# A change to a kernel

A Trainium2 kernel in Tile. Each change is traced through the code before it is run; then its result is given, and at the end why.

## The inputs

From the reference program:

~~~python
D_MODEL = 1024
BATCH = 1
SEQ = 256
DEPTH = 2
GRID_W = 64
CTX_LEN = 256
EPS = 1e-6
NEG_INF = -1e30
N_MOD = 6
D_FF = 4 * D_MODEL
ROPE_BASE = 10000.0
HY_WIDTH = D_MODEL // 2
HY_SHORT = 3
HY_EMB = 33
HY_BANDS = (HY_EMB - 1) // 2
HY_HIDDEN = 64
HY_TARGET = 1e-2
HY_FAST_PCT = 0.3
HY_SLOW_PCT = 1.5
HY_MIN_DECAY = -math.log(HY_TARGET) / HY_SLOW_PCT
HY_MAX_DECAY = -math.log(HY_TARGET) / HY_FAST_PCT
ATT_HEADS = 8
ATT_KV_HEADS = 2
ATT_GROUP = ATT_HEADS // ATT_KV_HEADS
HEAD_DIM = 64
ATT_WIDTH = ATT_HEADS * HEAD_DIM
KV_WIDTH = ATT_KV_HEADS * HEAD_DIM
WINDOW = 128
BLOCK = 128
EV_IN = 3 * HY_WIDTH + ATT_WIDTH + 2 * KV_WIDTH
EV_OUT = HY_WIDTH + ATT_WIDTH
RET_HEADS = 4
RET_DK = D_MODEL // RET_HEADS
RET_DV = 2 * RET_DK
RET_CHUNK = 128
RET_QK = RET_HEADS * RET_DK
RET_V = RET_HEADS * RET_DV
OD_IN = 2 * RET_QK + 3 * RET_V
OD_OUT = RET_V
N_EVEN = (DEPTH + 1) // 2
N_ODD = DEPTH // 2
kernel_name = 'hybrid_hyena_swa_retention_dit'
~~~

The reference program's inputs, by name, type and shape:

~~~text
x: float32 [1, 256, 1024]
c: float32 [1, 1024]
ctx: float32 [1, 256, 1024]
c_ctx: float32 [1024]
ada_w: float32 [2, 1024, 6144]
ada_b: float32 [2, 6144]
norm_mix_g: float32 [2, 1024]
norm_mlp_g: float32 [2, 1024]
mlp_w1: float32 [2, 1024, 4096]
mlp_w2: float32 [2, 4096, 1024]
ev_w_in: float32 [1, 1024, 2304]
ev_w_out: float32 [1, 1024, 1024]
hy_conv_w: float32 [1, 3, 1536]
hy_conv_b: float32 [1, 1536]
hy_w1: float32 [1, 33, 64]
hy_b1: float32 [1, 64]
hy_w2: float32 [1, 64, 64]
hy_b2: float32 [1, 64]
hy_w3: float32 [1, 64, 1024]
hy_freq: float32 [1, 64]
hy_decay: float32 [1, 2, 512]
hy_bias: float32 [1, 512]
attn_sink: float32 [1, 8]
od_w_in: float32 [1, 1024, 8192]
od_w_out: float32 [1, 2048, 1024]
ret_log_rate: float32 [1, 2, 4]
final_g: float32 [1024]
~~~

## The kernel

This version passes the check below. Parts that the changes do not touch are left out, as marked.

~~~python
import math
import numpy as np
import concourse.bass as bass
import concourse.tile as tile
from concourse import mybir
F32 = mybir.dt.float32
F32R = mybir.dt.float32r
BF16 = mybir.dt.bfloat16
AF = mybir.ActivationFunctionType
ALU = mybir.AluOpType
AX = mybir.AxisListType
P = 128
D = 1024
KT = 8
SEQ = 256
TOK = 512
D_FF = 4096
EPS = 1e-6
GRID_W = 64
HY = 512
NFREQ = 256
NEG = -1e30
TWO_PI = 2.0 * math.pi
MAGIC = 1.5 * 2.0**23
RET_HEADS = 4
PRIO = 400
NORM_PRIO = 700
START_PRIO = 2000
T2_MLP, T2_EVEN, T2_ODD = 8, 8, 6
EVEN_MORE = 1
SH_A, SC_A, G_A, SH_M, SC_M, G_M = range(6)
PAR = {}
# ... lines 33 to 40 left out
N_PAR = _n
CST = {}
# ... lines 43 to 46 left out
N_CST = _n
def unit_list():
    u = []
    def a(name, kts, c0):
        u.append((name, tuple(kts), tuple(range(c0, c0 + 128))))
    def b(name, cols, js=range(4)):
        for j in js:
            u.append((name, (2 * j, 2 * j + 1), tuple(cols)))
    def mlp(layer):
        def w1(g):
            if g == 0:
                b(f"w1_{layer}", range(512))
            for m in range(4 if g == 0 else 0, 8):
                a(f"w1_{layer}", range(8), g * 1024 + m * 128)
        def w2(g):
            for m in range(8):
                a(f"w2_{layer}", range(8 * g, 8 * g + 8), m * 128)
# ... lines 64 to 69 left out
    def qcols(t):
        return [*range(iq + 64 * t, iq + 64 * t + 64), *range(iq + 64 * (4 + t), iq + 64 * (4 + t) + 64)]
    b("ev_in", [*range(ik, ik + 128), *range(iv, iv + 128), *qcols(0), *qcols(1)])
    for t in (2, 3):
        u.append(("ev_in", tuple(range(8)), tuple(qcols(t))))
    for i in range(4):
        a("ev_in", range(8), 512 + 128 * i)
# ... lines 77 to 91 left out
    mlp(1)
    return u
def od_out_units(u, hd):
    for mp in range(4):
        u.append(("od_out", tuple(range(4 * hd, 4 * hd + 4)), tuple(range(256 * mp, 256 * mp + 256))))
class Build:
    def __init__(self, tc, I, out, dbg=None):
        self.tc, self.nc, self.I, self.out, self.dbg = tc, tc.nc, I, out, dbg
        nc = self.nc
        self.V, self.S, self.G, self.PE = nc.vector, nc.scalar, nc.gpsimd, nc.tensor
        self.queue = []
        self.n_units = len(unit_list())
        self.unit_made = 0
    def dump(self, name, ap):
        if self.dbg is not None and name in self.dbg:
            self.nc.sync.dma_start(self.dbg[name], ap)
    def mm(self, o, lhsT, rhs, start, stop):
        return self.PE.matmul(o, lhsT=lhsT, rhs=rhs, start=start, stop=stop)
    def mm3(self, o, lhs, rhs, first, last):
        (lh, ll), (rh, rl) = lhs, rhs
        self.mm(o, lh, rh, first, False)
        self.mm(o, lh, rl, False, False)
        self.last_mm = self.mm(o, ll, rh, False, last).ins
    def tt(self, o, a, b, op, eng=None):
        (eng or self.V).tensor_tensor(o, a, b, op=op)
    def lo(self, o, x, hi, eng=None):
        self.tt(o, x, hi.bitcast(F32), ALU.subtract, eng)
    def psm(self):
        return self.ps.tile([P, 512], F32, tag="m", name="psm", bufs=3)
    def psa(self):
        return self.ps.tile([P, 512], F32, tag="a", name="psa", bufs=3)
    def four(self):
        return [self.psm(), self.psm(), self.psm(), self.psa()]
    def psd(self):
        return self.ps.tile([P, 512], F32, tag="d", name="psd", bufs=1)
    def psn(self):
        return self.ps.tile([P, 512], F32, tag="n", name="psn", bufs=1)
    def t2(self, n=512):
        return self.tmp2.tile([P, n], F32, tag="t2", name="t2", bufs=self.n_t2)
    def nq(self):
        return self.tmp.tile([P, 512], F32, tag="nq", name="nq", bufs=4)
    def raw(self, src):
        t = self.wp.tile([P, 1024], F32, tag="raw", name="raw", bufs=5)
        self.last_dma = self.nc.sync.dma_start(t, src).ins
        return t
    def make_unit(self):
        with self.tc.high_priority(PRIO):
            src = self.raw(self.I["w"][self.unit_made])
            hi = self.wp.tile([P, 1024], F32R, tag="wh", name="wh", bufs=3)
            lo = self.wp.tile([P, 1024], F32R, tag="wl", name="wl", bufs=3)
            self.S.copy(hi, src)
            self.lo(lo, src, hi)
        self.unit_made += 1
        return hi, lo
    def unit(self, ahead=2):
        while len(self.queue) < ahead and self.unit_made < self.n_units:
            self.queue.append(self.make_unit())
        return self.queue.pop(0)
    def ada_mm(self, ps, kt, j, n, rhs):
        self.PE.matmul(
            ps[32 * j : 32 * j + 32, 0:n], lhsT=self.csil[:, kt, :], rhs=rhs,
            start=kt == 0, stop=kt == 7, tile_position=(0, 32 * j),
        )
    def ada_out(self, layer, ps, n, runs):
        sb = self.tmp.tile([P, n], F32, tag="ad", name="ad", bufs=1)
        self.S.copy(sb, ps[:, 0:n])
        yield 1
        nb = n // P
        ps2 = ps
        for b in range(nb):
            self.PE.transpose(ps2[:, P * b : P * b + P], sb[:, P * b : P * b + P], self.ident)
        src = ps2[:, 0:n].rearrange("p (b j x) -> p j b x", b=nb, j=4)
        for vec, kt, nk, f in runs:
            nj = nk // nb
            m = self.mod[layer][:, vec, kt : kt + nk]
            p0 = PAR[f"ada_b{layer}"][0] + 8 * vec + kt
            bias = self.par[:, p0 : p0 + nk].rearrange("p (j b) -> p j b", b=nb).unsqueeze(3).to_broadcast([P, nj, nb, 2])
            self.tt(m.rearrange("p (j b) i -> p j b i", b=nb), src[:, f // nb : f // nb + nj, :, 0:2], bias, ALU.add)
            if vec in (SC_A, SC_M):
                g0 = PAR[("mix_g" if vec == SC_A else "mlp_g") + str(layer)][0] + kt
                g = self.par[:, g0 : g0 + nk].unsqueeze(2).to_broadcast([P, nk, 2])
                self.V.scalar_tensor_tensor(m, m, 1.0, g, op0=ALU.add, op1=ALU.mult)
    def ada_first(self, fg):
        raws = []
        for c in range(4):
            if c == 2:
                self.queue.append(self.make_unit())
            raws.append(self.raw(self.I["ada0"][fg, c]))
            self.last_load = self.last_dma
        ps = self.psd() if fg % 2 == 0 else self.psa()
        for c in range(4):
            for h in range(2):
                for j in range(4):
                    self.ada_mm(ps, 2 * c + h, j, P, raws[c][:, 512 * h + P * j : 512 * h + P * j + P])
            if c < 3:
                yield 1
        for _ in self.ada_out(0, ps, P, [(SH_A, 2 * fg, 2, 0), (SC_A, 2 * fg, 2, 2)]):
            yield 1
        yield 1
    def ada(self, layer, *vecs):
        ps = self.psd()
        n = 256 * len(vecs)
        for kt in range(KT):
            raws = [self.raw(self.I["ada"][layer, v, kt]) for v in vecs]
            for j in range(4):
                c = j * n
                self.ada_mm(ps, kt, j, n, raws[c // 1024][:, c % 1024 : c % 1024 + n])
            if kt == KT - 1:
                for _ in self.ada_out(layer, ps, n, [(v, 0, 8, 8 * i) for i, v in enumerate(vecs)]):
                    pass
            yield
    def more(self, n=1):
        for _ in range(n):
            while self.adas:
                try:
                    next(self.adas[0])
                    break
                except StopIteration:
                    self.adas.pop(0)
    def all_adas(self):
        while self.adas:
            self.more()
    def square(self, kt, g):
        sq = self.nq()
        self.S.activation(sq[:, g], self.res[:, kt, g], AF.Square)
        return sq
    def sums(self, T, n):
        acc = self.nq()
        g = slice(0, T)
        first = self.square(0, g)
        for kt in range(1, n):
            sq = self.square(kt, g)
            self.tt(acc[:, g], (first if kt == 1 else acc)[:, g], sq[:, g], ALU.add)
        return acc
    def rstd(self, acc, n, g, psr):
        V = self.V
        N = g.stop - g.start
        nt = N // P
        for kt in range(n, KT - 1):
            sq = self.square(kt, g)
            self.tt(acc[:, g], acc[:, g], sq[:, g], ALU.add)
        parts = [acc] + ([self.square(KT - 1, g)] if n < KT else [])
        rs = self.inv_sqrt(self.rstd_sums(parts, g), nt, D)
        self.across(rs, nt, psr[:, g], self.nq())
        return psr[:, g]
    def rstd_sums(self, parts, g):
        nt = (g.stop - g.start) // P
        ps = self.psa()
        for i, x in enumerate(parts):
            for t in range(nt):
                ts = slice(g.start + t * P, g.start + t * P + P)
                self.mm(ps[:, 2 * t : 2 * t + 2], x[:, ts], self.ones[:, 0:2], i == 0 and t == 0, i == len(parts) - 1 and t == nt - 1)
        return ps[:, 0 : 2 * nt].rearrange("p (t x) -> p t x", x=2)[:, :, 0]
    def across(self, rs, n, ps, dg):
        dg = dg[:, : n * P]
        self.tt(
            dg.rearrange("p (t j) -> p t j", t=n),
            self.ident.unsqueeze(1).to_broadcast([P, n, P]),
            rs.unsqueeze(2).to_broadcast([P, n, P]), ALU.mult,
        )
        self.mm(ps, self.ones, dg, True, True)
    def inv_sqrt(self, x, n, count, eps=EPS):
        V = self.V
        v, r, a = (self.small.tile([P, 4], F32, tag=f"nw{i}", name="nw")[:, :n] for i in range(3))
        self.S.activation(r, x, AF.Sqrt, bias=self.eps if eps else 0.0, scale=1.0 / count)
        V.tensor_scalar(v, x, 1.0 / count, eps, op0=ALU.mult, op1=ALU.add)
        V.reciprocal(r, r)
        V.scalar_tensor_tensor(a, r, -0.5, r, op0=ALU.mult, op1=ALU.mult)
        self.tt(a, a, v, ALU.mult)
        V.scalar_tensor_tensor(r, a, 1.5, r, op0=ALU.add, op1=ALU.mult)
        return r
    def modulated(self, layer, sh, sc, psr, h, kt, g):
        mod = self.mod[layer]
        t = self.nq()
        hi, lo = h[kt]
        parts = []
        for i in range(2):
            s = slice(max(g.start, SEQ * i), min(g.stop, SEQ * i + SEQ))
            if s.start < s.stop:
                parts.append((s, mod[:, sc, kt, i : i + 1], mod[:, sh, kt, i : i + 1]))
        for s, a, b in parts:
            r = psr[:, s.start - g.start : s.stop - g.start]
            self.V.scalar_tensor_tensor(t[:, s], self.res[:, kt, s], a, r, op0=ALU.mult, op1=ALU.mult)
            self.S.activation(hi[:, s], t[:, s], AF.Identity, bias=b)
        for s, a, b in parts:
            self.last_v = self.V.scalar_tensor_tensor(lo[:, s], t[:, s], b, hi[:, s].bitcast(F32), op0=ALU.add, op1=ALU.subtract).ins
    def norm(self, layer, sh, sc, T, h):
        acc = self.sums(T, 5)
        lat, ctx = slice(0, SEQ), slice(SEQ, TOK)
        with self.tc.high_priority(NORM_PRIO):
            both = self.psn()
            psr = self.rstd(acc, 5, lat, both)
            mod = lambda r, kt, g: self.modulated(layer, sh, sc, r, h, kt, g)
            for kt in range(4):
                mod(psr, kt, lat)
            if T == TOK:
                psc = self.rstd(acc, 5, ctx, both)
                mod(psr, 4, lat)
                mod(psr, 5, lat)
                for kt in range(6):
                    mod(psc, kt, ctx)
                    if kt < 2:
                        mod(psr, 6 + kt, lat)
                mod(psc, 6, ctx)
                mod(psc, 7, ctx)
            else:
                for kt in range(4, 8):
                    mod(psr, kt, lat)
    def split(self, pool, tag, src, n):
        hi = pool.tile([P, n], F32R, tag=tag, name="hi")
        lo = pool.tile([P, n], F32R, tag=tag, name="lo")
        self.S.copy(hi, src)
        self.lo(lo, src, hi)
        return hi, lo
    def add_res(self, ps, layer, vec, m, g):
        for i in range(2):
            s = slice(max(g.start, SEQ * i), min(g.stop, SEQ * i + SEQ))
            if s.start < s.stop:
                r = self.res[:, m, s]
                self.V.scalar_tensor_tensor(r, ps[:, s], self.mod[layer][:, vec, m, i : i + 1], r, op0=ALU.mult, op1=ALU.add)
    def proj_split(self, h, T, lag=2):
        pss = self.four()
        us = {}
        def part(j, g, first, last):
            if j not in us:
                us[j] = self.unit()
            wh, wl = us[j]
            for x in range(2):
                kt = 2 * j + x
                for m in range(4):
                    c = x * 512 + m * 128
                    self.mm3(
                        pss[m][:, g], (wh[:, c : c + 128], wl[:, c : c + 128]), (h[kt][0][:, g], h[kt][1][:, g]),
                        first and x == 0, last and x == 1,
                    )
# ... lines 327 to 335 left out
        return pss
    def proj_k(self, h, pss, kts, first, last, u=None, x0=0, ms=range(4)):
        wh, wl = u or self.unit()
        for x, kt in enumerate(kts):
            for m in ms:
                c = (x + x0) * 512 + m * 128
                self.mm3(pss[m], (wh[:, c : c + 128], wl[:, c : c + 128]), h[kt], first and x == 0, last and x == len(kts) - 1)
    def proj_a(self, h, T, ps=None, u=None, g=None, first=True, last=True):
        ps = self.psm() if ps is None else ps
        wh, wl = u or self.unit()
        g = g or slice(0, T)
        for kt in range(8):
            c = kt * 128
            self.mm3(
                ps[:, g], (wh[:, c : c + 128], wl[:, c : c + 128]), (h[kt][0][:, g], h[kt][1][:, g]),
                first and kt == 0, last and kt == 7,
            )
        return ps
    def tail(self, h, T, layer, vec, ms):
        if T == SEQ:
            for m in ms:
                self.add_res(self.proj_a(h, T), layer, vec, m, slice(0, T))
            return
        us = [self.unit() for _ in ms]
        pss = [self.psm() for _ in ms]
        for i in range(2):
            g = slice(SEQ * i, SEQ * i + SEQ)
            for m, u, ps in zip(ms, us, pss):
                self.proj_a(h, T, ps, u, g)
                self.add_res(ps, layer, vec, m, g)
    def mlp(self, layer, T, spread=0):
        tc = self.tc
        with tc.tile_pool(name=f"mlp{layer}", bufs=1, reuse_waits="tile") as pool:
# ... lines 369 to 371 left out
            if layer == 1:
                with self.tc.issue_after(self.last_mm):
                    self.all_adas()
            hid = {}
            def evac(g, m, ps):
                if m == 0:
                    hid[g] = [
                        (pool.tile([P, 4 * T], F32R, tag="hh", name="hh", bufs=4), pool.tile([P, 4 * T], F32R, tag="hl", name="hl", bufs=4))
                        for _ in range(2)
                    ]
                hh, hl = hid[g][m // 4]
                sl = slice((m % 4) * T, (m % 4) * T + T)
                r = self.t2()
                self.S.activation(r[:, :T], ps[:, :T], AF.Relu)
                q = self.t2()
                self.tt(q[:, :T], r[:, :T], r[:, :T], ALU.mult)
                self.S.copy(hh[:, sl], q[:, :T])
                self.lo(hl[:, sl], q[:, :T], hh[:, sl])
            def w1(g):
                m0 = 0
                if g == 0:
                    for m, ps in enumerate(self.proj_split(h, T)):
                        evac(g, m, ps)
                    m0 = 4
                for m in range(m0, 8):
                    evac(g, m, self.proj_a(h, T))
                    self.more(spread)
            def w2(g):
                hs = []
                for kt in range(8):
                    hh, hl = hid[g][kt // 4]
                    sl = slice((kt % 4) * T, (kt % 4) * T + T)
                    hs.append((hh[:, sl], hl[:, sl]))
                for m in range(5 if g == 3 else 8):
                    self.add_res(self.proj_a(hs, T), layer, G_M, m, slice(0, T))
                if g == 3:
                    self.tail(hs, T, layer, G_M, (5, 6, 7))
# ... lines 409 to 413 left out
    def h_tiles(self, pool, T):
        h = []
        for i in range(2):
            hh = pool.tile([P, 4 * T], F32R, tag=f"hx{i}", name="hx")
            hl = pool.tile([P, 4 * T], F32R, tag=f"hy{i}", name="hy")
            h += [(hh[:, j * T : j * T + T], hl[:, j * T : j * T + T]) for j in range(4)]
        return h
    def sine(self, o, ps, n, par):
        V = self.V
        fr, b = par
        a = self.t2()[: 64, :n]
        k = self.t2()[: 64, :n]
        V.tensor_scalar(a, ps, b, fr, op0=ALU.add, op1=ALU.mult)
        yield
        V.tensor_scalar(k, a, 1.0 / TWO_PI, MAGIC, op0=ALU.mult, op1=ALU.add)
        yield
        V.tensor_scalar(k, k, MAGIC, None, op0=ALU.subtract)
        yield
        c1 = 6.28125
        c2 = float(np.float32(np.round((TWO_PI - c1) * 2**21) / 2**21))
        c3 = float(np.float32(TWO_PI - c1 - c2))
        for c in (c1, c2, c3):
            V.scalar_tensor_tensor(a, k, -c, a, op0=ALU.mult, op1=ALU.add)
            yield
        lim = 3.1415925
        V.tensor_scalar(a, a, lim, -lim, op0=ALU.min, op1=ALU.max)
        self.S.activation(o, a, AF.Sin)
    def filter_loads(self, pool):
        nc, I = self.nc, self.I
        self.hp = pool.tile([64, 384], F32, tag="c2", name="hyp")
        nc.sync.dma_start(self.hp, I["hyp"])
        row = pool.tile([1, 1536], F32, tag="pt", name="row")
        nc.sync.dma_start(row, I["hyrow"])
        for i in range(4):
            nc.sync.dma_start(self.res[:, 2 * i : 2 * i + 2], I["x"][:, 2 * i : 2 * i + 2])
        w3 = pool.tile([64, 1024], F32, tag="pt", name="w3")
        nc.sync.dma_start(w3, I["w3"])
        self.filter_in = w3, row
    def start(self, pool, h):
        tc, nc, V, S = self.tc, self.nc, self.V, self.S
        hp, (w3, row) = self.hp, self.filter_in
        everything = slice(0, TOK)
        engines = {mybir.EngineType.PE, mybir.EngineType.Activation, mybir.EngineType.DVE}
        b1, b2, fr = (self.par[:64, PAR["hy"][0] + i : PAR["hy"][0] + i + 1] for i in range(3))
        t0 = CST["tneg"][0]
        hid = pool.tile([64, 512], F32, tag="c2", name="hid")
        dexp = pool.tile([P, 2, 2, 512], F32, tag="zt", name="dexp")
        ht = pool.tile([P, 2, 2, 512], F32, tag="zt", name="ht")
        def steps(g, n=99):
            for _ in range(n):
                if next(g, 0) == 0:
                    break
        with tc.manual_schedule(engines=engines):
            sq = {}
            def square(kt):
                sq[kt] = self.t2()
                S.activation(sq[kt], self.res[:, kt], AF.Square)
            def add(a, b, eng=None):
                self.tt(sq[a], sq[a], sq.pop(b), ALU.add, eng)
            def table(f):
                S.activation(self.small.tile([P, 4], F32, tag="pre", name="pre")[:, 0:1], self.eps, f)
            table(AF.Silu)
            c0 = PAR["cc"][0]
            S.activation(self.csil[:, :, 0:2], self.par[:, c0 : c0 + 16].rearrange("p (k i) -> p k i", i=2), AF.Silu)
            table(AF.Sin)
            S.activation(row[:, 0:1024], row[:, 0:1024], AF.Abs)
            pm1 = self.psa()
            self.mm(pm1[:64, :256], hp[:, 0:64], hp[:, 64:320], True, True)
            square(0)
            square(1)
            dec = []
            for i in range(2):
                dec.append(self.psm())
                self.mm(dec[i], self.ones[0:1, :], row[:, 512 * i : 512 * i + 512], True, True)
            sine = self.sine(hid[:, 0:256], pm1[:64, :256], 256, (fr, b1))
            steps(sine, 6)
            square(2)
            steps(sine)
            add(0, 2)
            square(3)
            add(1, 3, self.G)
            pm2 = self.psa()
            self.mm(pm2[:64, :256], hp[:, 320:384], hid[:, 0:256], True, True)
            square(4)
            square(5)
            add(0, 4)
            add(1, 5, self.G)
            square(6)
            square(7)
            sine = self.sine(hid[:, 256:512], pm2[:64, :256], 256, (fr, b2))
            steps(sine, 2)
            add(0, 6)
            steps(sine, 2)
            add(0, 7)
            steps(sine, 2)
            add(0, 1)
            steps(sine)
            table(AF.Sqrt)
            ada = self.ada_first(0)
            steps(ada, 1)
            rs = self.rstd_sums([sq[0]], everything)
            rs = self.inv_sqrt(rs, 4, D)
            steps(ada, 1)
            psh = [self.psa(), self.psa()]
            for i in range(2):
                self.mm(psh[i], hid[:, 256:384], w3[:, 512 * i : 512 * i + 512], True, True)
            psr = self.psn()
            self.across(rs, 4, psr, self.t2())
            steps(ada, 1)
            def exps(t):
                for i in range(2):
                    S.activation(dexp[:, t, i], dec[i], AF.Exp, scale=self.cst[:, t0 + t : t0 + t + 1])
            def hts(t):
                for i in range(2):
                    self.tt(ht[:, t, i], psh[i], dexp[:, t, i], ALU.mult)
            exps(0)
            steps(ada, 1)
            exps(1)
            nxt = self.ada_first(1)
            steps(ada)
            for fg in range(4):
                ks = (2 * fg, 2 * fg + 1)
                ada = nxt
                for kt in ks:
                    self.modulated(0, SH_A, SC_A, psr, h, kt, everything)
                    if kt == 0:
                        hts(0)
                        pss = self.four()
                u = self.queue.pop(0)
                pk = lambda x, ms: self.proj_k(h, pss, ks[x : x + 1], fg == 0 and x == 0, fg == 3 and x == 1, u, x, ms)
                if fg < 3:
                    steps(ada, 1)
                pk(0, (0, 1))
                if fg < 3:
                    steps(ada, 1)
                pk(0, (2, 3))
                pk(1, (0,))
                if fg < 3:
                    steps(ada, 1)
                pk(1, (1, 2))
                if fg < 3:
                    steps(ada, 1)
                pk(1, (3,))
                if fg == 0:
                    psh = [self.psa(), self.psa()]
                    for i in range(2):
                        self.mm(psh[i], hid[:, 384:512], w3[:, 512 * i : 512 * i + 512], True, True)
                    hts(1)
                if fg < 3:
                    if fg < 2:
                        nxt = self.ada_first(fg + 2)
                    steps(ada)
        V.memset(ht[0:1, 0, 1, :], 0.0)
        self.ht = ht
        return pss
    def filter_norm(self, pool):
        nc, V, S, G = self.nc, self.V, self.S, self.G
        ht = self.ht
        acc = None
        for i in range(4):
            sq = self.t2()
            S.activation(sq, ht[:, i // 2, i % 2], AF.Square)
            if i:
                self.tt(acc, acc, sq, ALU.add, G)
            else:
                acc = sq
        rs = self.inv_sqrt(self.rstd_sums([acc], slice(0, 512)), 4, 1, 0.0)
        rn = pool.tile([P, 512], F32, tag="c2", name="rn")
        psr = self.psa()
        self.across(rs, 4, psr, self.t2())
        S.copy(rn, psr)
        bias = self.hybias = pool.tile([P, 512], F32, tag="c2", name="hybias")
        ps = self.psa()
        self.mm(ps, self.ones[0:1, :], self.filter_in[1][:, 1024:], True, True)
        S.copy(bias, ps)
        eo = self.eo = pool.tile([P, 2, 2, 512], F32, tag="zt", name="eo")
        self.tt(eo[:, 0], ht[:, :, 0], ht[:, :, 1], ALU.add)
        self.tt(eo[:, 1], ht[:, :, 0], ht[:, :, 1], ALU.subtract)
        self.rn = rn
    def filter(self, pool):
        nc, V, S = self.nc, self.V, self.S
        eo, rn, bias = self.eo, self.rn, self.hybias
        dft = self.dft_raw
        w0 = CST["wf"][0]
        self.hr = pool.tile([P, 2, 512], F32, tag="hr", name="hr")
        self.hi = pool.tile([P, 2, 512], F32, tag="hi", name="hi")
        self.hn = pool.tile([P, 512], F32, tag="hn", name="hn")
        def spec(o, tab, which, ft, real):
            ps = self.psa()
            for t in range(2):
                self.mm(ps, dft[:, tab, t, ft * 128 : ft * 128 + 128], eo[:, which, t], t == 0, t == 1)
            a = self.t2()
            self.tt(a, ps, rn, ALU.mult)
            if real:
                self.tt(a, a, bias, ALU.add)
            S.activation(o, a, AF.Copy, scale=self.cst[:, w0 + ft : w0 + ft + 1])
        for ft in range(2):
            spec(self.hr[:, ft], 0, 0, ft, True)
            spec(self.hi[:, ft], 1, 1, ft, False)
        V.memset(self.hi[0:1, 0, :], 0.0)
        spec(self.hn, 1, 0, 0, True)
        t = self.t2()
        S.copy(t[0:1, :], self.hn[0:1, :])
        S.copy(self.hn, self.hr[:, 0])
        S.copy(self.hn[0:1, :], t[0:1, :])
    def conv(self, ps, idx, u=None):
        w0, b0 = PAR["conv_w"][0], PAR["conv_b"][0]
        w = [self.par[:, w0 + 12 * j + idx : w0 + 12 * j + idx + 1] for j in range(3)]
        u = self.t2() if u is None else u
        self.S.activation(u, ps, AF.Identity, scale=w[1], bias=self.par[:, b0 + idx : b0 + idx + 1])
        pv = ps.rearrange("p (g t) -> p g t", g=2)
        uv = u.rearrange("p (g t) -> p g t", g=2)
        self.V.scalar_tensor_tensor(uv[:, :, 1:], pv[:, :, :-1], w[0], uv[:, :, 1:], op0=ALU.mult, op1=ALU.add)
        self.V.scalar_tensor_tensor(uv[:, :, :-1], pv[:, :, 1:], w[2], uv[:, :, :-1], op0=ALU.mult, op1=ALU.add)
        return u
    def rope2d(self, ps, pool):
        x = self.t2()
        self.S.copy(x, ps)
        sw = self.t2()
        lat = x[:, :SEQ]
        self.V.stream_shuffle(sw[:, :SEQ], lat, mask=[(i + 16) % 32 for i in range(32)])
        self.tt(sw[:, :SEQ], sw[:, :SEQ], self.rope[:, 1], ALU.mult)
        self.tt(lat, lat, self.rope[:, 0], ALU.mult)
        self.tt(lat, lat, sw[:, :SEQ], ALU.add)
        return self.split(pool, "c2", x, 512)
    def even(self):
        tc, nc, V, S, G, I = self.tc, self.nc, self.V, self.S, self.G, self.I
        with tc.tile_pool(name="even", bufs=1, reuse_waits="tile") as pool0:
            class Sized:
                bufs = {"c2": 10, "zt": 2, "x0": 1, "y": 4, "pt": 2}
                def tile(self, shape, dt, tag, name):
                    return pool0.tile(shape, dt, tag=tag, name=name, bufs=self.bufs.get(tag, 1))
            pool = Sized()
            self.tmp2, self.n_t2 = pool0, T2_EVEN
            self.rope = pool.tile([P, 2, SEQ], F32, tag="rope", name="rope")
            self.mask = pool.tile([P, 2, P], BF16, tag="mask", name="mask")
            self.identb = pool.tile([P, P], BF16, tag="identb", name="identb")
            self.dft_raw = pool.tile([P, 3, 2, 256], F32, tag="x0", name="dftraw")
            hy = [pool.tile([P, 2048], F32R, tag="y", name="hy") for _ in range(4)]
# ... lines 653 to 658 left out
            with tc.issue_after(self.last_load):
                nc.sync.dma_start(self.dft_raw, I["dft"])
                nc.sync.dma_start(self.rope, I["rope2"])
                mask_f = self.t2(256)
                nc.sync.dma_start(mask_f, I["mask2"])
            self.filter_norm(pool)
            self.filter(pool)
            V.tensor_copy(self.mask, mask_f.rearrange("p (a b) -> p a b", a=2))
            V.tensor_copy(self.identb, self.ident)
            pk, pv, pq0, pq1 = pss
            k = self.rope2d(pk, pool)
            q = [self.rope2d(pq0, pool)]
            vsb = self.t2()
            S.copy(vsb, pv)
            vz = [pool.tile([P, 4, P], F32R, tag=f"v{x}", name="v") for x in range(2)]
# ... lines 674 to 678 left out
            self.lo(vz[1], pvt3, vz[0])
            q.append(self.rope2d(pq1, pool))
            dft = []
            for tab in range(3):
                th = pool.tile([P, 2, 256], F32R, tag=f"dh{tab}", name="dh")
                tl = pool.tile([P, 2, 256], F32R, tag=f"dl{tab}", name="dl")
                S.copy(th, self.dft_raw[:, tab])
                self.lo(tl, self.dft_raw[:, tab], th)
                dft.append((th, tl))
            zt = [pool.tile([P, 4, 512], F32R, tag="zt", name="zt") for _ in range(2)]
            x1 = {}
            x0 = None
            def item(n):
                nonlocal x0
                if n < 2:
                    q.append(self.rope2d(self.proj_a(h, TOK), pool))
                elif n < 10:
                    i = (n - 2) // 2
# ... lines 697 to 699 left out
                    z = self.conv(self.proj_a(h, TOK), 8 + i)
                    self.tt(z, x1.pop(i), z, ALU.mult)
                    pz = self.psm()
                    for t in range(4):
# ... lines 704 to 708 left out
                else:
                    if x0 is None:
                        x0 = pool.tile([P, 4, 512], F32, tag="x0", name="x0")
                    self.conv(self.proj_a(h, TOK), n - 10, x0[:, n - 10])
            cat = [None] * 8
            heads = [self.attention(pool, t, u, k, vz, cat) for t in range(4) for u in range(2)]
            n_item = 0
            def items(n):
                nonlocal n_item
                for _ in range(n):
                    if n_item < 14:
                        item(n_item)
                        n_item += 1
                        self.more(EVEN_MORE)
            self.adas = [self.ada(0, G_A, SH_M), self.ada(0, SC_M, G_M)]
            self.qs = q
            next(heads[0])
            items(1)
            for n in range(8):
                next(heads[n])
                items(1)
                if n < 7:
                    next(heads[n + 1])
                if n % 4 != 3:
                    items(1)
                next(heads[n])
            items(14)
            S.activation(self.small.tile([P, 4], F32, tag="pre", name="pre"), self.last_sm, AF.Sqrt)
            Y = {}
            for g in range(2):
                yh = pool.tile([P, 2, 2, 512], F32R, tag="y", name="yh")
                yl = pool.tile([P, 2, 2, 512], F32R, tag="y", name="yl")
                Y[g] = (yh, yl)
                for ft in range(2):
                    fs = slice(ft * 128, ft * 128 + 128)
                    zz = []
                    for tab in range(2):
                        ps = self.psa()
                        for t in range(2):
                            self.mm3(ps, (dft[tab][0][:, t, fs], dft[tab][1][:, t, fs]), (zt[0][:, 2 * g + t], zt[1][:, 2 * g + t]), t == 0, t == 1)
                        zz.append(ps)
                    zr, zi = zz
                    hr, hi = self.hr[:, ft], self.hi[:, ft]
                    hr2 = hr if ft else self.hn
                    for ri, (a1, b1, a2, b2, op) in enumerate(((zr, hr, zi, hi, ALU.subtract), (zr, hi, zi, hr2, ALU.add))):
                        a, b = self.t2(), self.t2()
                        self.tt(a, a1, b1, ALU.mult)
                        self.tt(b, a2, b2, ALU.mult)
# ... lines 757 to 763 left out
            ch = pool.tile([P, 4, 512], F32R, tag="zt", name="ch")
            cl = pool.tile([P, 4, 512], F32R, tag="zt", name="cl")
            for ct in range(4):
                ps = self.psa()
                cs = slice(ct * P, ct * P + P)
                for g in range(2):
                    n = 0
                    for ft in range(2):
                        for ri in range(2):
# ... lines 773 to 777 left out
                            n += 1
                u = self.t2()
                self.tt(u, ps, x0[:, ct], ALU.mult)
                S.copy(ch[:, ct], u)
# ... lines 782 to 789 left out
    def attention(self, pool, t, u, k, vz, cat):
        V, S, G = self.V, self.S, self.G
# ... lines 792 to 798 left out
        mx, sm, nm, es = (self.small.tile([P, 4], F32, tag=f"at{i}", name="at") for i in range(4))
        e = []
        for x in range(3):
            ps = self.psa()
            if x < 2:
                self.mm3(ps, (qh[:, x * P : x * P + P], ql[:, x * P : x * P + P]), (kh, kl), True, False)
                kb = (1 - x) * P
                self.mm(ps[:, kb : kb + P], self.identb, self.mask[:, x], False, True)
                V.reduce_max(mx[:, x : x + 1], ps, axis=AX.X)
            else:
                for c in range(2):
                    o = SEQ + c * P
                    self.mm3(ps[:, c * SEQ : c * SEQ + SEQ], (qh[:, o : o + P], ql[:, o : o + P]), (kh[:, SEQ:], kl[:, SEQ:]), True, True)
                V.reduce_max(mx[:, 2:4], ps.rearrange("p (c k) -> p c k", c=2), axis=AX.X)
            xs = slice(x, x + 1) if x < 2 else slice(2, 4)
            V.tensor_scalar(nm[:, xs], mx[:, xs], -0.125, nsink, op0=ALU.mult, op1=ALU.min)
            p = self.t2()
            for c in range(2 if x == 2 else 1):
                cs = slice(c * SEQ, c * SEQ + SEQ) if x == 2 else slice(0, 512)
                S.activation(p[:, cs], ps[:, cs], AF.Exp, bias=nm[:, x + c : x + c + 1], scale=0.125, accum_out=sm[:, x + c : x + c + 1])
            e.append(p)
        S.activation(es, nm, AF.Exp, bias=sink, scale=1.0)
        self.tt(sm, sm, es, ALU.add)
        V.reciprocal(sm, sm)
        self.last_sm = sm
        for x in range(3):
            for c in range(2 if x == 2 else 1):
                pc = e[x][:, c * SEQ : c * SEQ + SEQ] if x == 2 else e[x]
                V.tensor_scalar(pc, pc, sm[:, x + c : x + c + 1], None, op0=ALU.mult)
        yield
        pth = pool.tile([P, 6, SEQ], F32R, tag="pt", name="pth")
        ptl = pool.tile([P, 6, SEQ], F32R, tag="pt", name="ptl")
        for x in range(3):
            p = e[x]
            pt = self.psm()
            if x < 2:
                for kt in range(4):
                    self.PE.transpose(pt[:, kt * P : kt * P + P], p[:, kt * P : kt * P + P], self.ident)
                src = pt.rearrange("p (k c) -> p k c", k=4)
                dst = slice(0, 4), slice(x * P, x * P + P)
            else:
                for c in range(2):
                    for kt in range(2):
                        self.PE.transpose(pt[:, kt * SEQ + c * P : kt * SEQ + c * P + P], p[:, c * SEQ + kt * P : c * SEQ + kt * P + P], self.ident)
                src = pt.rearrange("p (k c) -> p k c", k=2)
                dst = slice(4, 6), slice(0, SEQ)
            S.copy(pth[:, dst[0], dst[1]], src)
            self.lo(ptl[:, dst[0], dst[1]], src, pth[:, dst[0], dst[1]])
        yield
        psv = self.psn()
        vh, vl = vz
        for kt in range(4):
# ... lines 851 to 853 left out
        if u == 0:
            cat[4 + t] = tuple(pool.tile([P, 512], F32R, tag="c2", name="cat") for _ in range(2))
        hi, lo = cat[4 + t]
        S.copy(hi[rows], psv[rows])
        self.lo(lo[rows], psv[rows], hi[rows])
        yield
    def odd(self):
        tc, nc, V, S, G, I = self.tc, self.nc, self.V, self.S, self.G, self.I
        with tc.tile_pool(name="odd", bufs=1, reuse_waits="tile") as pool:
            self.tmp2, self.n_t2 = pool, T2_ODD
            h = self.h_tiles(pool, TOK)
            rope = pool.tile([P, 6, SEQ], F32, tag="rope", name="rope1")
            nc.sync.dma_start(rope, I["rope1"])
            diff = pool.tile([P, 2, 512], F32, tag="diff", name="diff")
            nc.sync.dma_start(diff, I["diff"])
            tri = pool.tile([P, 2, P], F32, tag="tri", name="tri")
            nc.sync.dma_start(tri, I["tri"])
            lg = pool.tile([P, 8], F32, tag="lg", name="lg")
            r0 = PAR["rate"][0]
            self.norm(1, SH_A, SC_A, TOK, h)
            S.activation(lg, self.par[:, r0 : r0 + 8], AF.Exp)
            V.tensor_scalar(lg, lg, -1.0, None, op0=ALU.mult)
            def rot(dst, x, c, s, sign):
                pc = self.t2().rearrange("p (a b) -> p a b", a=2)
                pn = self.t2().rearrange("p (a b) -> p a b", a=2)
                cb = rope[:, c].unsqueeze(1).to_broadcast([P, 2, SEQ])
                sb = rope[:, s].unsqueeze(1).to_broadcast([P, 2, SEQ])
                self.tt(pc, x, cb, ALU.mult)
                self.tt(pn, x, sb, ALU.mult)
                for d, sg in zip(dst, sign):
                    a, b = (ALU.subtract, ALU.add) if sg > 0 else (ALU.add, ALU.subtract)
                    self.tt(d[:, 0], pc[:, 0], pn[:, 1], a)
                    self.tt(d[:, 1], pc[:, 1], pn[:, 0], b)
            def heads_qk(hd):
                pq, pl, pc = (x.rearrange("p (a b) -> p a b", a=2) for x in self.proj_qk(h, hd == 0))
                qh = pool.tile([P, 2, 2, SEQ], F32R, tag="qh", name="qh")
                ql = pool.tile([P, 2, 2, SEQ], F32R, tag="ql", name="ql")
                k = [
                    (pool.tile([P, 2, TOK], F32R, tag=f"kh{d}", name="kh"), pool.tile([P, 2, TOK], F32R, tag=f"kl{d}", name="kl"))
                    for d in range(2)
                ]
                pair = lambda: self.t2().rearrange("p (a b) -> p a b", a=2)
                def put(hi, lo, x):
                    S.copy(hi, x)
                    self.lo(lo, x, hi)
# ... lines 899 to 911 left out
            def values():
# ... lines 913 to 921 left out
                vh = pool.tile([P, 4, 512], F32R, tag="vh", name="vh")
                vl = pool.tile([P, 4, 512], F32R, tag="vl", name="vl")
# ... lines 924 to 927 left out
            def scores(hd, q, k):
                out = []
                for d in range(2):
                    E = self.t2()
                    S.activation(E, diff[:, d], AF.Exp, scale=lg[:, 4 * d + hd : 4 * d + hd + 1])
                    ms = slice(0, P) if d == 0 else slice(384, 512)
                    self.tt(E[:, ms], E[:, ms], tri[:, d], ALU.mult)
                    pa, pb = self.psa(), self.psa()
                    if d == 0:
                        blocks = [(pa, 0, 0, (0, 256), 0), (pa, 256, 1, (128, 256), 0), (pb, 0, 2, (0, 256), 256), (pb, 256, 3, (0, 256), 128)]
                    else:
                        blocks = [(pa, 0, 0, (0, 128), 384), (pa, 128, 1, (0, 256), 256), (pb, 0, 2, (0, 256), 128), (pb, 256, 3, (0, 256), 0)]
                    sh = pool.tile([P, 896], F32R, tag=f"sh{d}", name="sh")
                    sl = pool.tile([P, 896], F32R, tag=f"sl{d}", name="sl")
                    for half in range(2):
                        s = self.t2()
                        for ps, c, kt, (q0, q1), e0 in blocks[2 * half : 2 * half + 2]:
                            n = q1 - q0
# ... lines 946 to 953 left out
                        self.lo(sl[:, hs], s[:, : hs.stop - hs.start], sh[:, hs])
                    out.append((sh, sl))
                return out
            def gates():
                sg = pool.tile([P, 2, 2, 512], F32, tag="sg", name="sg")
# ... lines 959 to 975 left out
            def outs(s, v, sg):
                for t in range(2):
                    ss = self.small.tile([P, 4], F32, tag="ss", name="ss")[:, :2]
                    pso = []
                    for d in range(2):
                        ps = self.psn() if t and d else self.psa()
                        pso.append(ps)
                        bl = place[d][t]
                        for n, (kt, c) in enumerate(bl):
                            self.mm3(ps, (s[d][0][:, c : c + P], s[d][1][:, c : c + P]), (v[0][:, kt], v[1][:, kt]), n == 0, n == len(bl) - 1)
                        junk = self.t2()
                        S.activation(junk, ps, AF.Square, accum_out=ss[:, d : d + 1])
                    r = self.inv_sqrt(ss, 2, 512)
# ... lines 989 to 991 left out
            def yt(sg):
                yh = pool.tile([P, 4, SEQ], F32R, tag="yh", name="yth", bufs=2)
                yl = pool.tile([P, 4, SEQ], F32R, tag="yl", name="ytl", bufs=2)
                for t in range(2):
                    ps = self.psa()
                    for b in range(4):
                        self.PE.transpose(ps[:, b * P : b * P + P], sg[:, 0, t, b * P : b * P + P], self.ident)
                    src = ps.rearrange("p (b c) -> p b c", b=4)
                    ts = slice(t * P, t * P + P)
                    S.copy(yh[:, :, ts], src)
                    self.lo(yl[:, :, ts], src, yh[:, :, ts])
                return yh, yl
            def od_out(y):
                for mp in range(4):
                    wh, wl = self.unit()
                    ps = self.psa()
                    for x in range(2):
                        for b in range(4):
                            c = b * 256 + x * 128
                            self.mm3(ps[:, x * SEQ : x * SEQ + SEQ], (wh[:, c : c + 128], wl[:, c : c + 128]), (y[0][:, b], y[1][:, b]), b == 0, b == 3)
                    for x in range(2):
                        m = 2 * mp + x
                        r = self.res[:, m, :SEQ]
                        V.scalar_tensor_tensor(r, ps[:, x * SEQ : x * SEQ + SEQ], self.mod[1][:, G_A, m, 0:1], r, op0=ALU.mult, op1=ALU.add)
# ... lines 1016 to 1056 left out
    def run(self, stop=None):
        tc, nc, V, S, G, I = self.tc, self.nc, self.V, self.S, self.G, self.I
        from contextlib import ExitStack
        with ExitStack() as es:
            self.keep = es.enter_context(tc.tile_pool(name="keep", bufs=1))
            self.small = es.enter_context(tc.tile_pool(name="small", bufs=2))
            self.tmp = es.enter_context(tc.tile_pool(name="tmp", bufs=1))
            self.wp = es.enter_context(tc.tile_pool(name="wp", bufs=3))
            self.ps = es.enter_context(tc.tile_pool(name="ps", bufs=4, space=bass.MemoryType.PSUM))
# ... lines 1066 to 1068 left out
            self.par = keep.tile([P, N_PAR], F32, tag="par", name="par")
            nc.sync.dma_start(self.par, I["par"])
            self.cst = keep.tile([P, N_CST], F32, tag="cst", name="cst")
            nc.sync.dma_start(self.cst, I["cst"])
            self.ident = self.cst[:, CST["ident"][0] : CST["ident"][1]]
            self.res = keep.tile([P, KT, TOK], F32, tag="res", name="res")
            self.ones = keep.tile([P, P], F32, tag="ones", name="ones")
            V.memset(self.ones, 1.0)
            self.eps = keep.tile([P, 1], F32, tag="eps", name="eps")
            V.memset(self.eps, EPS)
            self.csil = keep.tile([P, KT, 32], F32, tag="csil", name="csil")
            V.memset(self.csil, 0.0)
            self.nsink = keep.tile([P, 8], F32, tag="nsink", name="nsink")
            s0 = PAR["sink"][0]
            V.tensor_scalar(self.nsink, self.par[:, s0 : s0 + 8], -1.0, None, op0=ALU.mult)
            self.mod = [keep.tile([P, 6, KT, 2], F32, tag=f"mod{i}", name="mod") for i in range(2)]
# ... lines 1085 to 1100 left out
    def final(self):
        lat = slice(0, SEQ)
        psr = self.rstd(self.sums(SEQ, 6), 6, lat, self.psn())
        f0 = PAR["fin_g"][0]
        for kt in range(KT):
            t = self.nq()
            self.V.scalar_tensor_tensor(t[:, lat], self.res[:, kt, lat], self.par[:, f0 + kt : f0 + kt + 1], psr, op0=ALU.mult, op1=ALU.mult)
            self.nc.sync.dma_start(self.out[:, kt], t[:, lat])
# ... lines 1109 to 1111 left out
    cst = np.zeros((P, N_CST), f4)
# ... lines 1113 to 1127 left out
    tt = (np.arange(256, dtype=f4) / f4(256))[:, None]
# ... lines 1129 to 1151 left out
def arrange(a):
    f = {}
    def feat(v):
        return np.asarray(v).reshape(-1, P).T
# ... lines 1156 to 1162 left out
    def put(name, v):
        par[:, PAR[name][0] : PAR[name][1]] = v
# ... lines 1165 to 1172 left out
    put("sink", np.tile(a["attn_sink"], (P, 1)))
    put("rate", np.tile(a["ret_log_rate"][0].reshape(1, 8), (P, 1)))
# ... lines 1175 to 1205 left out
def kernel(**inputs):
# ... lines 1207 to 1210 left out
    I = {
        n: nc.dram_tensor(f"in_{n}", v.shape, mybir.dt.from_np(v.dtype), kind="ExternalInput").ap()
        for n, v in arrays.items()
    }
    out = nc.dram_tensor("out", (P, KT, SEQ), F32, kind="ExternalOutput").ap()
# ... lines 1216 to 1221 left out
~~~

## The check

Each version is built for the chip and then run in the instruction-level simulator with its race detector on. The run must end, and the outputs must be finite and agree with the reference within bounds. A version can fail by a data race, a semaphore race, a deadlock, NaN or inf, wrong values, a read of memory that it has not written, or a refusal by the build. The simulator fills memory that was never written with NaN and refuses most reads of bytes that still belong to an earlier tile. Tile gives a tile its slot at its first write; tiles of one tag take their slots in the order in which the code first writes them, while other ready work may be reordered; a deadlock over slots is found when the kernel is built.

## Change 1, to the kernel above

~~~diff
--- before.py
+++ after.py
@@ -134,14 +134,17 @@
         t = self.wp.tile([P, 1024], F32, tag="raw", name="raw", bufs=5)
         self.last_dma = self.nc.sync.dma_start(t, src).ins
         return t
-    def make_unit(self):
+    def unit_raw(self):
+        src = self.raw(self.I["w"][self.unit_made])
+        self.unit_made += 1
+        return src
+    def make_unit(self, src=None):
         with self.tc.high_priority(PRIO):
-            src = self.raw(self.I["w"][self.unit_made])
+            src = src or self.unit_raw()
             hi = self.wp.tile([P, 1024], F32R, tag="wh", name="wh", bufs=3)
             lo = self.wp.tile([P, 1024], F32R, tag="wl", name="wl", bufs=3)
             self.S.copy(hi, src)
             self.lo(lo, src, hi)
-        self.unit_made += 1
         return hi, lo
     def unit(self, ahead=2):
         while len(self.queue) < ahead and self.unit_made < self.n_units:
@@ -175,7 +178,7 @@
         raws = []
         for c in range(4):
             if c == 2:
-                self.queue.append(self.make_unit())
+                self.first_raw = self.unit_raw()
             raws.append(self.raw(self.I["ada0"][fg, c]))
             self.last_load = self.last_dma
         ps = self.psd() if fg % 2 == 0 else self.psa()
@@ -514,55 +517,53 @@
             rs = self.rstd_sums([sq[0]], everything)
             rs = self.inv_sqrt(rs, 4, D)
             steps(ada, 1)
-            psh = [self.psa(), self.psa()]
-            for i in range(2):
-                self.mm(psh[i], hid[:, 256:384], w3[:, 512 * i : 512 * i + 512], True, True)
-            psr = self.psn()
-            self.across(rs, 4, psr, self.t2())
-            steps(ada, 1)
+            def hts(t):
+                psh = [self.psa(), self.psa()]
+                for i in range(2):
+                    self.mm(psh[i], hid[:, 256 + P * t : 384 + P * t], w3[:, 512 * i : 512 * i + 512], True, True)
+                yield
+                for i in range(2):
+                    self.tt(ht[:, t, i], psh[i], dexp[:, t, i], ALU.mult)
             def exps(t):
                 for i in range(2):
                     S.activation(dexp[:, t, i], dec[i], AF.Exp, scale=self.cst[:, t0 + t : t0 + t + 1])
-            def hts(t):
-                for i in range(2):
-                    self.tt(ht[:, t, i], psh[i], dexp[:, t, i], ALU.mult)
+            turn = hts(0)
+            next(turn)
             exps(0)
             steps(ada, 1)
+            psr = self.psn()
+            self.across(rs, 4, psr, self.t2())
+            u = self.make_unit(self.first_raw)
+            steps(ada, 1)
+            nxt = self.ada_first(1)
             exps(1)
-            nxt = self.ada_first(1)
             steps(ada)
+            steps(turn)
             for fg in range(4):
                 ks = (2 * fg, 2 * fg + 1)
                 ada = nxt
                 for kt in ks:
                     self.modulated(0, SH_A, SC_A, psr, h, kt, everything)
                     if kt == 0:
-                        hts(0)
                         pss = self.four()
-                u = self.queue.pop(0)
                 pk = lambda x, ms: self.proj_k(h, pss, ks[x : x + 1], fg == 0 and x == 0, fg == 3 and x == 1, u, x, ms)
-                if fg < 3:
-                    steps(ada, 1)
                 pk(0, (0, 1))
                 if fg < 3:
-                    steps(ada, 1)
+                    steps(ada, 2)
                 pk(0, (2, 3))
-                pk(1, (0,))
                 if fg < 3:
-                    steps(ada, 1)
-                pk(1, (1, 2))
+                    v = self.make_unit(self.first_raw)
+                pk(1, (0, 1))
                 if fg < 3:
-                    steps(ada, 1)
-                pk(1, (3,))
-                if fg == 0:
-                    psh = [self.psa(), self.psa()]
-                    for i in range(2):
-                        self.mm(psh[i], hid[:, 384:512], w3[:, 512 * i : 512 * i + 512], True, True)
-                    hts(1)
-                if fg < 3:
+                    steps(ada, 2)
                     if fg < 2:
                         nxt = self.ada_first(fg + 2)
+                pk(1, (2, 3))
+                if fg < 3:
                     steps(ada)
+                    u = v
+                if fg == 0:
+                    steps(hts(1))
         V.memset(ht[0:1, 0, 1, :], 0.0)
         self.ht = ht
         return pss
~~~

### Trace

1. The hunks in order.
   - `unit_raw` is new: it loads one `raw` tile (bufs=5) and raises `unit_made`. `make_unit(src=None)` takes a loaded tile or loads one, then writes `wh` and `wl` (bufs=3).
   - `ada_first`, at c == 2, stores `self.first_raw` instead of queueing a finished unit.
   - In the prelude, `hts` becomes a generator holding its two `psa` tiles. `across`, `exps`, `make_unit`, the ada steps and the filter multiplies move.
   - In the loop, the `hts(0)` call and `queue.pop` go. `u`/`v` replace the queue, the ada steps are regrouped, and `steps(hts(1))` moves to the end of trip 0.

2. Generator counting for `ada_first`. One `next` runs the five loads and the c=0 matmuls. The second runs c=1 and the third c=2. The fourth runs c=3 (no yield there) plus `self.S.copy(sb, ps[:, 0:n])`. The fifth runs the transposes and the writes of `mod`, and the sixth ends it. In the prelude the calls are 1 (c0), 1 (c1), 1 (c2), 1 (c3 and copy), then `steps(ada)`, which finishes. So `mod` for kt 0 and 1 is written before the first `modulated`.

3. Is `self.first_raw` set before it is read? `nxt = self.ada_first(1)` runs no body, so it cannot replace the name early. The first `next` on `ada_first(0)` stores unit 0, and `u = self.make_unit(self.first_raw)` comes after three of them. In trip 0, `steps(ada, 2)` enters `ada_first(1)` and stores unit 1 before `v = self.make_unit(...)`. Trip 1 stores unit 2 and trip 2 stores unit 3.

4. Does each trip multiply with its own weights? `pk` reads `u` when called. Trip 0 uses unit 0 in all four calls, and `u = v` follows `pk(1, (2, 3))`. Trips 1, 2 and 3 use units 1, 2 and 3. At fg=3 nothing steps the old generator. `unit_made` ends at 4, so the next `unit()` loads unit 4. The old queue was also empty here, after four appends and four pops.

5. Accumulation coverage. The calls give m = 0,1 and 2,3 for x=0, then 0,1 and 2,3 for x=1, so each m gets both k tiles once per trip. The first flag holds at fg=0, x=0; the last at fg=3, x=1. Each m owns one 2 KiB bank, so one group's start cannot clear another's bits; by the Trainium skill's PSUM page that clearing reaches a bank times the written quadrants. Ada column groups use four different quadrants of their own bank. The interleaving is harmless.

6. `raw` slots. `ada_first(0)` fills five: r0, r1, U0, r2, r3. `ada_first(1)` needs all five again, so could U0, now kept longer, block it? U0's readers are the copy and `lo` in `make_unit`, placed before any `next` on `ada_first(1)`. r0 to r3 were read by matmuls in the prelude. `ada_first(2)` starts in trip 1 and needs U1, read by trip 0's `make_unit`. `ada_first(3)` in trip 2 needs U2, read in trip 1. Every release precedes its taker in the fixed PE, Activation and DVE order.

7. `wh`/`wl` slots. Units 0, 1 and 2 take three. Unit 3 in trip 2 needs unit 0's, last read at the end of trip 0. No cycle.

8. Tag `a`, three banks. pm1, pm2 and the sums tile come first. `hts(0)` takes two, freed by the two `sine` runs already emitted. `steps(turn)` frees both before the loop. In trip 0, `pss[3]` has its first write in `pk(0, (2, 3))`, after the ada tile's first write in `steps(ada, 2)`. Slots go at first write, so the ada tile takes one and `pss[3]` another.
   `hts(1)` then takes two tiles with only three banks in all: `pss[3]` stays live. The ada tile's last readers are the `mod` writes in `steps(ada)`, just above `steps(hts(1))`. Two are therefore free. In trip 2, `ada_first(3)` takes one after those multiplies. This holds.

9. Tags `m`, `d` and `n`. `dec` holds two `m` banks until `exps(1)`, which is before the loop. `pss[0]`, `pss[1]` and `pss[2]` then fit. Tag `d` serves fg 0 and fg 2; fg 0 is finished by the prelude's `steps(ada)`. Tag `n` is written by `across` before any `modulated` and read to the end of the loop.

10. Does delaying `across` lose `rs` or its scratch? `rs` is a `nw1` tile, bufs=2, and no other `inv_sqrt` runs between. `sb` (tag `ad`, bufs=1) is rewritten only after the transposes of the previous group. No more `t2` tiles are drawn than before.

11. Filter data. For t=0 the slice `256 + P * t : 384 + P * t` is 256:384, for t=1 it is 384:512, the same columns as before, with matching partitions (64) against `w3`. `exps(0)` writes `dexp[:, 0]` before `steps(turn)` reads it; `exps(1)` writes `dexp[:, 1]` before `hts(1)`. Tag `zt` has dexp written first, then ht, in 2 slots. The memset of `ht[0:1, 0, 1, :]` still follows all of them.
    `hts` yields None, and `next(g, 0) == 0` is false for None, so `steps(turn)` goes on to the multiplies and `steps(hts(1))` runs whole.

12. Operand legality: the multiply has one PSUM input (`psh`) and one SBUF input on the vector engine. The PSUM page allows at most one tensor input from PSUM there. `make_unit` uses the same kinds of operand as before.

13. `src or self.unit_raw()` tests the truth of a tile. With Python's default a tile is true; were it length-based, 128 rows would also be true. A truth test that raised would be builder behaviour, not shown. If it were false, the loads would shift, but nothing printed suggests that.

14. The unit load in `ada_first` is no longer inside `make_unit`'s `high_priority(PRIO)`. Loads of tag `raw` keep code order, and the copy depends on its own load, so only timing moves. `last_load` is still set after each ada load. The omitted lines in `run` are not judged.

15. Weighing: no printed line yields a cycle, a stale read or a wrong weight. The riskiest new access is `hts(1)` taking two `a` banks while `pss[3]` is live, closed by `steps(ada)` directly before it; next is the longer hold of `first_raw`, closed by `make_unit` before the next generator's first step. The forecast is a pass, with a small remainder for the tile truth test and unseen lines.

Verdict before the run: it passes the check (chance of passing: 91 in 100).

### Result

The version passed the check.

## Why change 1 passed

A near version deadlocked:

~~~text
DeadlockException: Deadlock detected!
Tile psm_257 (needed by I-270, InstMatmult from kernel.py::109) is waiting for a slot of tag 'm' of pool 'ps' (bufs=3); all of that tag's slots are held by psm_123, psm_125, psm_256.
Tile raw_374 (needed by I-375, InstDMACopy from kernel.py::135) is waiting for a slot of tag 'raw' (without tag= or offset=, a tile's tag is its name) of pool 'wp' (bufs=5); all of that tag's slots are held by raw_273, raw_275, raw_279, raw_281, raw_372.
If the tiles on a line above must be live at the same time, raise bufs= for their tag or give some of them another tag.
  line 1214, in kernel: with tile.TileContext(nc, schedule_with_timeline_sim=True) as tc:
~~~

From that version to this one:

~~~diff
--- before.py
+++ after.py
@@ -522,11 +522,13 @@
                 for i in range(2):
                     self.mm(psh[i], hid[:, 256 + P * t : 384 + P * t], w3[:, 512 * i : 512 * i + 512], True, True)
-                for i in range(2):
-                    S.activation(dexp[:, t, i], dec[i], AF.Exp, scale=self.cst[:, t0 + t : t0 + t + 1])
                 yield
                 for i in range(2):
                     self.tt(ht[:, t, i], psh[i], dexp[:, t, i], ALU.mult)
+            def exps(t):
+                for i in range(2):
+                    S.activation(dexp[:, t, i], dec[i], AF.Exp, scale=self.cst[:, t0 + t : t0 + t + 1])
             turn = hts(0)
             next(turn)
+            exps(0)
             steps(ada, 1)
             psr = self.psn()
@@ -535,4 +537,5 @@
             steps(ada, 1)
             nxt = self.ada_first(1)
+            exps(1)
             steps(ada)
             steps(turn)
~~~

The tightest place is tag `m`, with `bufs=3`. `dec` holds two of its slots from the decay matmuls until the last `AF.Exp` that reads them, and `pss = self.four()` needs three for its `psm` tiles. In this version `exps(1)` stands before the loop. Both `dec` banks are therefore read out before `pk(0, (0, 1))` writes the first two projection tiles.

In the near version the exponentials sat inside `hts(t)`. Those for t=1 ran only with `steps(hts(1))`, at the end of trip 0 and behind every `pk` call of that trip. The message fits: `psm_123` and `psm_125` are likely `dec`, `psm_256` is likely `pss[0]`, and `psm_257`, needed by I-270 (`InstMatmult`), is likely `pss[1]`. That matmul waits for a slot whose release is an Activation read placed behind the copy in `ada_out`, and that copy waits for ada matmuls placed behind this matmul on PE, so the order closes a cycle. The `raw_374` line is likely a consequence: its slots wait for work placed behind the stuck matmul.

The deciding rule is that a slot is taken at first write and freed after its tile's last access, for `dec` the last `Exp` that reads it. The first half comes from the stated check. The second half is not stated there, but the message, which lists the waiting tile and the three holders, agrees with it. The counts come from the code.

On a chip. No chip run of this version is shown, and a pass in the simulator leaves that open.

The trace in hindsight. The forecast was right. Step 9 decided it: "`dec` holds two `m` banks until `exps(1)`, which is before the loop", which leaves three banks for `pss[0]` to `pss[2]`. Step 15 ranked the two `a` banks of `hts(1)` and the hold of `first_raw` as riskiest; the near run deadlocked on tag `m`, which step 15 did not name. Recounted: six `next` calls per `ada_first`, five `raw` tiles, three `wh` slots and `unit_made` ending at 4 all agree with the code. Step 13 rested on a guess about `src or self.unit_raw()`, and step 14 left omitted lines in `run` unjudged. The pass settles both as far as the check reaches.

To carry over. When work in a manually ordered section moves across a loop, list for each PSUM tag the tiles still awaiting their last reader at the next first writes. Here the last `Exp` reading `dec[0]` had to precede the second `m` tile of the projection, and the last one reading `dec[1]` the third.
